# A change to a kernel

A Trainium2 kernel in raw Bass. Each change is traced through the code before it is run; then its result is given, and at the end why.

## The inputs

From the reference program:

~~~python
D_MODEL = 1024
BATCH = 1
SEQ = 2048
DEPTH = 1
CHUNK = 64
HEAD_DIM = 64
ROPE_THETA = 10000.0
EPS = 1e-6
MASK_VALUE = -1e30
BRANCH_W = D_MODEL // 2
N_BRANCH = 3
SWA_HEADS = BRANCH_W // HEAD_DIM
SWA_KV_HEADS = 2
SWA_WINDOW = 128
SWA_WIN_CHUNKS = SWA_WINDOW // CHUNK
DSA_HEADS = BRANCH_W // HEAD_DIM
IDX_HEADS = 4
IDX_DIM = 64
DSA_TOPK_MAX = 256
DSA_QBLOCK = 128
MEM_LEN = 256
MEM_HEADS = 4
MEM_HEAD_DIM = BRANCH_W // MEM_HEADS
A_Q = SWA_HEADS * HEAD_DIM
A_KV = SWA_KV_HEADS * HEAD_DIM
B_Q = DSA_HEADS * HEAD_DIM
B_KV = HEAD_DIM
B_QI = IDX_HEADS * IDX_DIM
B_KI = IDX_DIM
B_WI = IDX_HEADS
C_Q = MEM_HEADS * MEM_HEAD_DIM
GATE_COLS = N_BRANCH * D_MODEL
SPLIT_SIZES = (A_Q, A_KV, A_KV, BRANCH_W,
               B_Q, B_KV, B_KV, B_QI, B_KI, B_WI, BRANCH_W,
               C_Q, BRANCH_W,
               GATE_COLS)
IN_COLS = sum(SPLIT_SIZES)
kernel_name = "hybrid_swa_sink_dsa_memxattn_gated"
_drawn_inputs = setup_inputs
def setup_inputs(seed: int = 0) -> dict:
    key = jax.random.key(seed)
    ks = jax.random.split(key, 12)
    x = jax.random.normal(ks[0], (BATCH, SEQ, D_MODEL), jnp.float32)
    mem = jax.random.normal(ks[1], (BATCH, MEM_LEN, D_MODEL), jnp.float32)
    offsets = jax.random.randint(ks[2], (BATCH, 1), 0, 16, dtype=jnp.int32) * CHUNK
    positions = (jnp.arange(SEQ, dtype=jnp.int32)[None, :] + offsets).astype(jnp.int32)
    g_in = 1.0 + 0.02 * jax.random.normal(ks[3], (DEPTH, D_MODEL), jnp.float32)
    w_in = jax.random.normal(ks[4], (DEPTH, D_MODEL, IN_COLS), jnp.float32) * D_MODEL ** -0.5
    attn_sinks = 0.5 * jax.random.normal(ks[5], (DEPTH, SWA_HEADS), jnp.float32)
    g_mem = 1.0 + 0.02 * jax.random.normal(ks[6], (DEPTH, D_MODEL), jnp.float32)
    w_mem_kv = jax.random.normal(ks[7], (DEPTH, D_MODEL, 2 * BRANCH_W), jnp.float32) * D_MODEL ** -0.5
    w_branch = jax.random.normal(ks[8], (DEPTH, N_BRANCH, BRANCH_W, D_MODEL), jnp.float32) * BRANCH_W ** -0.5
    w_out = jax.random.normal(ks[9], (DEPTH, D_MODEL, D_MODEL), jnp.float32) * D_MODEL ** -0.5
    g_final = 1.0 + 0.02 * jax.random.normal(ks[10], (D_MODEL,), jnp.float32)
    return {'x': x, 'mem': mem, 'positions': positions, 'g_in': g_in, 'w_in': w_in,
            'attn_sinks': attn_sinks, 'g_mem': g_mem, 'w_mem_kv': w_mem_kv,
            'w_branch': w_branch, 'w_out': w_out, 'g_final': g_final}
def setup_inputs(seed=0):
    import zlib
    import numpy as np
    out = dict(_drawn_inputs(seed))
    spreads = {}
    factors = {'g_in': 8.0, 'attn_sinks': 8.0, 'g_mem': 8.0, 'g_final': 2.922}
    for name, (base, spread) in spreads.items():
        noise = np.random.default_rng([zlib.crc32(name.encode()), seed]).standard_normal(out[name].shape)
        drawn = base * np.exp(spread * noise) if base else spread * noise
        out[name] = __import__('jax').numpy.asarray(drawn.astype(out[name].dtype))
    for name, factor in factors.items():
        out[name] = (out[name] * factor).astype(out[name].dtype)
    return out
~~~

## The kernel

This version passes the check below. Parts that the changes do not touch are left out, as marked.

~~~python
from contextlib import ExitStack
import numpy as np
import concourse.bass as bass
from concourse import mybir
F32, F32R, I32 = mybir.dt.float32, mybir.dt.float32r, mybir.dt.int32
ALU = mybir.AluOpType
ACT = mybir.ActivationFunctionType
AX = mybir.AxisListType
P = 128
D, SEQ, MEM = 1024, 2048, 256
KC = D // P
BW = D // 2
BC = BW // P
T = 512
NG = SEQ // T
NT = T // P
CHUNK, HD = 64, 64
# ... lines 18 to 20 left out
MASKED = -1e30
LOWEST = -3.4028234663852886e38
A_Q, A_K, A_V, A_Z = 0, 512, 640, 768
# ... lines 24 to 26 left out
    def __init__(self, kind, role=None, source=None, src=None, which=None, branch=None, g=None, i=None,
                 h=None, m=None, tt=None, of=None, n=None, col=None, kc=None, width=None, moving=None, n_tok=None,
                 first=None, keys=None, chunks=None, groups=None, items=None, parts=None, unit=None,
                 wt=None, u=None, evac=None, used=None, f=None, x=None, y=None, k=None, a=None, tr=None,
                 p=None, before=None, turn_r=None):
        self.kind = kind
        self.role, self.source, self.src, self.which, self.branch, self.g = role, source, src, which, branch, g
        self.i, self.h, self.m, self.tt, self.of, self.col = i, h, m, tt, of, col
        self.kc, self.width, self.moving, self.n_tok, self.first, self.keys = kc, width, moving, n_tok, first, keys
        self.chunks, self.groups, self.items, self.parts, self.unit, self.wt = chunks, groups, items, parts, unit, wt
        self.u, self.evac, self.used, self.f, self.x, self.y = u, evac, used, f, x, y
        self.k, self.a, self.tr, self.p, self.before, self.turn_r, self.n = k, a, tr, p, before, turn_r, n
def order_of_work():
# ... lines 40 to 50 left out
    def unit(role, src, col, kc=KC, width=P, moving="h", n_tok=T, **more):
        st = Step("unit", role=role, src=src, col=col, kc=kc, width=width, moving=moving,
                  n_tok=n_tok, wt=take("wt"), u=take("u"), **more)
        freed(pj_freed, "act", "pj")
        st.evac = pj_freed[-1][1]
        if role in ("kv", "qi", "kiw", "q", "ak", "av", "mv"):
            st.f = take("f")
        if role in ("z", "mk", "cq", "gate"):
# ... lines 59 to 66 left out
    def turned(specs):
        units = []
        for k in range(len(specs) + 2):
            if k < len(specs):
                role, src, col, more = specs[k]
                units.append(unit(role, src, col, **more))
            if k >= 2:
                st = units[k - 2]
                banks = {"kv": 2, "qi": 4, "kiw": 1, "q": 2, "ak": 4}.get(st.role, 0)
                if banks:
                    steps.append(Step("restack", unit=st, tr=take("tr", banks), k=st.k, before=n["stacked"]))
                    n["stacked"] = n["tr"]
            if 1 <= k <= len(specs):
                st = units[k - 1]
                if st.role not in ("av", "mv"):
                    st.k = take("k")
                steps.append(Step("turn", unit=st, tr=take("tr")))
                st.turn_r = steps[-1].tr
# ... lines 85 to 90 left out
    def attention(branch, g):
        if branch == "b":
            items, keys = [(tt, h) for tt in range(NT) for h in range(8)], T * (g + 1)
            chunks = [(c, min(1024, keys - c)) for c in range(0, keys, 1024)]
        else:
# ... lines 96 to 103 stand in the diff
            for c, size in chunks:
                it.chunks.append((c, size, take("s")))
                if branch == "b":
# ... lines 107 to 112 left out
        group.x = n["x"]
# ... lines 114 to 136 left out
    for g in range(NG):
# ... lines 138 to 145 left out
        st = Step("index", g=g, keys=T * (g + 1), parts=[], tr=n["tr"])
        for tt in range(NT):
# ... lines 148 to 160 left out
        attention("c", g)
        branch(2, g)
        for i in range(4):
# ... lines 164 to 170 stand in the diff
        for i in range(4):
            unit("z", "w_in", B_Z + i * P, i=i, g=g, y=n["y"])
        select_bits(g, 10)
        steps.append(Step("select", g=g, keys=T * (g + 1)))
        turned([("q", "w_in", B_Q + i * P, dict(g=g, i=i, of="b")) for i in range(4)])
# ... lines 176 to 182 left out
def hybrid_block(nc, x, mem, positions, g_in, w_in, attn_sinks, g_mem, w_mem_kv, w_branch, w_out,
# ... lines 184 to 194 left out
    with ctx:
        at = [(nc.sbuf_base + 63) // 64 * 64]
        def sb(name, shape, dt=F32, offset=None):
            size = int(np.prod(shape[1:])) * (1 if dt == mybir.dt.uint8 else 4)
            if offset is None:
                offset, at[0] = at[0], at[0] + (size + 31) // 32 * 32
            return nc.alloc_sbuf_tensor_at(name, shape, dt, offset=offset)
        def region(size):
            at[0] += size
            return at[0] - size
        def sem(name):
            return ctx.enter_context(nc.semaphore(name))
# ... lines 207 to 215 stand in the diff
        rows = sb("rows", [P, NT, D], offset=score_at + 2 * SEQ * 4)
        merged_at = region(16384)
# ... lines 218 to 232 stand in the diff
        t2 = sb("t2", [P, T], offset=p_at + 6144)
        stack = sb("stack", [P, 2, 1024], F32R, offset=p_at + 8192)
        rel = sb("rel", [P, 2, 1024], offset=p_at + 8192)
        pt_at = region(8192)
        ptH = sb("ptH", [P, 2, T], F32R, offset=pt_at)
# ... lines 238 to 245 stand in the diff
        wi = sb("wi", [P, NT, 4])
        inv = sb("inv", [P, 32])
        posi, posf = sb("posi", [P, SEQ // P], I32), sb("posf", [P, SEQ // P])
# ... lines 249 to 252 left out
        rden, top, den = (sb(n, [P, 2, NT]) for n in ("rden", "top", "den"))
        snk, esnk, nmx, psum = (sb(n, [P, 2, NT]) for n in ("snk", "esnk", "nmx", "psum"))
        bits = sb("bits", [P, 5, NT], I32)
        ubits, cand, flip, thr, gi = (bits[:, i, :] for i in range(5))
        assert at[0] <= nc.sbuf_usable_end, at[0]
# ... lines 258 to 263 stand in the diff
            return ap.unsqueeze(2).broadcast_to([P, n, 2, HD])
        def tabled(table, n):
            return table[:, :, :].unsqueeze(2).broadcast_to([P, NT, n, 32])
        mKH = memkv[:, 0:1024].rearrange("p (h m) -> p h m", h=4)
        mKL = memkv[:, 1024:2048].rearrange("p (h m) -> p h m", h=4)
        mVH = memkv[:, 2048:3072].rearrange("p (t n) -> p t n", t=2)
        mVL = memkv[:, 3072:4096].rearrange("p (t n) -> p t n", t=2)
        PJ = [ctx.enter_context(nc.psum_tensor(f"PJ{i}", [P, T], F32)) for i in range(2)]
        TR = [ctx.enter_context(nc.psum_tensor(f"TR{i}", [P, T], F32)) for i in range(2)]
        SC = [ctx.enter_context(nc.psum_tensor(f"SC{i}", [P, 1024], F32)) for i in range(2)]
# ... lines 274 to 278 left out
        S = {n: sem(n) for n in names}
# ... lines 280 to 293 left out
        def _(sp):
# ... lines 295 to 308 left out
            for st in steps:
# ... lines 310 to 322 left out
                elif st.kind == "split_m":
                    sp.wait_ge(S["y_lo"], st.y)
                    sp.dma_start(rows[:, :, :], x_v[st.g]).then_inc(S["rows_in"], 16)
                    sp.dma_start(gfin[:, :], g_final.unsqueeze(0).broadcast_to([P, D])).then_inc(S["gfin_in"], 16)
                elif st.kind == "finish":
                    sp.wait_ge(S["out_ready"], st.g + 1)
                    sp.dma_start(out_v[st.g], rows[:, :, :]).then_inc(S["store"], 16)
# ... lines 330 to 334 left out
        def _(pe):
            def transposes(tr, blocks, parts=False):
                if tr >= 2:
                    pe.wait_ge(S["tr_free"], tr - 1)
                for at_col, src in blocks:
                    k, m = src.shape[0], src.shape[1]
                    bank = TR[tr % 2][0:m, at_col:at_col + k]
# ... lines 342 to 351 stand in the diff
                        lhs = qst[:, it.h, it.tt * P:(it.tt + 1) * P]
                        for o in range(0, size, 512):
                            nc.tensor.matmul(bank[:, o:o + 512], lhs, kA[:, c + o:c + o + 512], start=True, stop=False)
                            last = nc.tensor.matmul(bank[:, o:o + 512], lhs, kB[:, c + o:c + o + 512], start=False, stop=True)
                    for tt in range(NT):
                        o = tt * 256
                        tok = slice(tt * P, (tt + 1) * P)
                        if branch == "a":
                            lhs, kv = qst[:, it.h, tok], it.h // 4
                            keys = slice(tt * P, tt * P + 256)
                            nc.tensor.matmul(bank[:, o:o + 256], identR[:, :], wmask[:, 0 if g == 0 and tt == 0 else 1, :],
                                             start=True, stop=False)
                            nc.tensor.matmul(bank[:, o:o + 256], lhs, wkA[:, kv, keys], start=False, stop=False)
                            last = nc.tensor.matmul(bank[:, o:o + 256], lhs, wkB[:, kv, keys], start=False, stop=True)
                        elif branch == "c":
                            qh, ql = qst[:, it.h, tok], qst[:, 4 + it.h, tok]
                            nc.tensor.matmul(bank[:, o:o + 256], qh, mKH[:, it.h, :], start=True, stop=False)
# ... lines 369 to 412 stand in the diff
                if st.kind == "norm":
                    nt = 2 if st.source == "mem" else NT
                    pe.wait_ge(S["scaled"], norms.index(st) + 1)
# ... lines 416 to 418 left out
                elif st.kind == "unit":
                    pe.wait_ge(S["lo_ready"], st.wt + 1)
                    if st.moving == "y":
                        pe.wait_ge(S["y_lo"], st.y)
# ... lines 423 to 449 left out
                elif st.kind == "index":
                    pe.wait_ge(S["tr_free"], st.tr)
                    for tt, h, c, size, s, _ in st.parts:
                        wait_bank(pe, s_freed, s, "s")
                        for o in range(0, size, 512):
                            for i in range(2):
                                last = nc.tensor.matmul(SC[s % 2][:, o:o + 512], qst[:, 4 * i + h, tt * P:(tt + 1) * P],
                                                        kiS[:, c + o:c + o + 512], start=(i == 0), stop=(i == 1))
                        last.then_inc(S["s_full"], 1)
                elif st.kind == "attention":
                    if st.branch == "c":
                        pe.wait_ge(S["mixed"], st.x)
                        if st.g:
# ... lines 463 to 477 stand in the diff
                        tt, half = divmod(j, 2)
                        transposes(st.tr + j, [(m * P, ob[:, 4 * half + m, tt * P:(tt + 1) * P]) for m in range(4)])
        @block.scalar
        def _(act):
            def split_hi(wt):
# ... lines 483 to 486 left out
                nc.scalar.activation(tile_of(wH, un), tile_of(raw, un), ACT.Copy).then_inc(S["hi_ready"], 1)
            n_squares = [0]
            def squares(tiles, src, junk):
                for t in range(tiles):
# ... lines 491 to 493 left out
                    nc.scalar.activation(junk[:, :], src[:, t, :], ACT.Square,
                                         accum_out=ssq[:, t:t + 1]).then_inc(S["squared"], 1)
            def root(n, tiles):
                act.wait_ge(S["var_ready"], n)
                nc.scalar.activation(rstd[:, 0:tiles], var[:, 0:tiles], ACT.Sqrt).then_inc(S["rooted"], 1)
# ... lines 499 to 508 stand in the diff
                    bank = SC[it.chunks[0][2] % 2]
                    for tt in range(NT):
                        cols = slice(tt * 256, tt * 256 + 256)
# ... lines 512 to 524 stand in the diff
            split_hi(1)
            for st in steps:
# ... lines 527 to 539 left out
                elif st.kind == "norm":
                    nt = 2 if st.source == "mem" else NT
                    for k in range(KC):
                        act.wait_ge(S["tr_full"], st.tr + k + 1)
                        nc.scalar.activation(hH[:, k, 0:nt * P], TR[(st.tr + k) % 2][:, 0:nt * P], ACT.Copy,
                                             scale=gcol[:, 0 if st.source == "mem" else 1, k:k + 1]).then_inc(S["h_hi"], 1)
                elif st.kind == "unit":
# ... lines 547 to 568 left out
                    elif st.role == "gate":
                        nc.scalar.activation(sg[:, st.x % 2, :], bank, ACT.Sigmoid).then_inc(S["act_pj"], 1)
                    elif st.role == "up":
                        nc.scalar.activation(ub[:, (st.x + 1) % 2, :], PJ[(st.u + 1) % 2][:, :], ACT.Copy).then_inc(S["act_pj"], 1)
                    elif st.role == "out":
                        nc.scalar.activation(ob[:, st.m, :], bank, ACT.Copy).then_inc(S["act_pj"], 1)
                elif st.kind == "turn":
                    turn_r.append(st.tr)
                elif st.kind == "restack":
                    un = st.unit
                    act.wait_ge(S["roped"], st.k + 1)
                    if st.k:
                        act.wait_ge(S["tr_full"], st.before)
# ... lines 582 to 584 left out
                    else:
                        last = nc.scalar.activation(stack_view(0, nh), twice(t1_heads(nh), NT * nh), ACT.Copy)
                    last.then_inc(S["stack_hi"], 1)
                elif st.kind == "index":
                    for tt, h, c, size, s, n in st.parts:
                        act.wait_ge(S["s_full"], s + 1)
                        if n >= 2:
                            act.wait_ge(S["rel_used"], n - 1)
# ... lines 593 to 605 stand in the diff
                elif st.kind == "split_m":
                    act.wait_ge(S["mixed"], st.x)
                    for half in range(2):
                        nc.scalar.activation(hH[:, 4 * half:4 * half + 4, :], merged[:, 4 * half:4 * half + 4, :],
                                             ACT.Copy).then_inc(S["m_hi"], 1)
# ... lines 611 to 616 left out
        def _(pool):
            done = [0]
            def link(ins):
                done[0] += 1
                ins.then_inc(S["pool_step"], 1)
                pool.wait_ge(S["pool_step"], done[0])
            def split_lo(wt):
# ... lines 624 to 633 stand in the diff
            link(nc.gpsimd.memset(wmask[0:64, :, 192:256].bitcast(F32), MASKED))
            link(nc.gpsimd.memset(wmask[64:128, :, 0:128].bitcast(F32), MASKED))
# ... lines 636 to 645 stand in the diff
                if st.kind == "unit":
                    if st.wt + 2 < len(units):
# ... lines 648 to 651 left out
                    if st.role == "mk":
                        nc.gpsimd.tensor_tensor(mKL[:, st.h, :], b, mKH[:, st.h, :].bitcast(F32), ALU.subtract).then_inc(S["mixed"], 1)
                    elif st.role == "cq":
                        nc.gpsimd.tensor_tensor(qst[:, 4 + st.i, :], b, qst[:, st.i, :].bitcast(F32), ALU.subtract).then_inc(S["mixed"], 1)
                    elif st.role == "z":
# ... lines 657 to 660 left out
                        nc.gpsimd.tensor_tensor(zs[:, st.i, :], a, b, ALU.mult).then_inc(S["mixed"], 1)
                    elif st.role == "up":
                        for half in range(2):
# ... lines 664 to 666 left out
                            if st.first:
                                nc.gpsimd.tensor_tensor(sum_m, a, b, ALU.mult).then_inc(S["mixed"], 1)
# ... lines 669 to 671 left out
                elif st.kind == "restack":
# ... lines 673 to 675 left out
                    hi = stack_view(0, nh).bitcast(F32)
                    if un.role in ("q", "kiw"):
                        last = nc.gpsimd.tensor_tensor(stack_view(0, nh)[:, :, 1, :], t1_heads(nh), hi[:, :, 0, :], ALU.subtract)
                    else:
                        last = nc.gpsimd.tensor_tensor(stack_view(1, nh), twice(t1_heads(nh), NT * nh), hi, ALU.subtract)
                    last.then_inc(S["stack_lo"], 1)
# ... lines 682 to 688 stand in the diff
                    pool.wait_ge(S["y_hi"], st.y + 1)
                    nc.gpsimd.tensor_tensor(ysL[:, :, :], zs[:, :, :], ysH[:, :, :].bitcast(F32), ALU.subtract).then_inc(S["y_lo"], 1)
                elif st.kind == "split_m":
                    for half in range(2):
                        pool.wait_ge(S["m_hi"], 2 * st.g + half + 1)
                        ms = slice(4 * half, 4 * half + 4)
                        last = nc.gpsimd.tensor_tensor(hL[:, ms, :], merged[:, ms, :], hH[:, ms, :].bitcast(F32), ALU.subtract)
                    last.then_inc(S["m_lo"], 1)
        @block.vector
        def _(dve):
            done = [0]
            def link(ins):
                done[0] += 1
                ins.then_inc(S["dve_step"], 1)
                dve.wait_ge(S["dve_step"], done[0])
            TT, TS, STT = nc.vector.tensor_tensor, nc.vector.tensor_scalar, nc.vector.scalar_tensor_tensor
# ... lines 705 to 720 left out
            def tables(g):
# ... lines 722 to 729 left out
                for i in range(2):
# ... lines 731 to 739 left out
                    TS(folded, folded, 3.1415925, -3.1415925, ALU.min, ALU.max).then_inc(S["ang_ready"], 1)
            def rope(un, tr, k):
                bank = TR[tr % 2]
                dve.wait_ge(S["tr_full"], tr + 1)
                cols = bank[:, 0:NT * P].rearrange("p (t c) -> p t c", t=NT)
                nh = 1 if un.role in ("kv", "kiw") else 2
                if k:
# ... lines 747 to 755 stand in the diff
                src4 = cols[:, :, 0:nh * HD].rearrange("p t (n c) -> p t n c", c=32)
                t1v = t1[:, 0:NT * nh * HD].rearrange("p (t n c) -> p t n c", t=NT, c=32)
                t2v = t2[:, 0:NT * nh * HD].rearrange("p (t n c) -> p t n c", t=NT, c=32)
                TT(t1v, src4, tabled(cos, n), ALU.mult)
# ... lines 760 to 766 left out
                TT(a[:, :, 1, :], a[:, :, 1, :], b[:, :, 1, :], ALU.add).then_inc(S["roped"], 1)
            def put(tr, dst):
                dve.wait_ge(S["tr_full"], tr + 1)
                nc.vector.tensor_copy(dst, TR[tr % 2][:, :]).then_inc(S["tr_free"], 1)
            def window_values(un, tr):
                dve.wait_ge(S["tr_full"], tr + 1)
                if un.role == "av":
                    dst = wv[:, HD + 2 * P:HD + 10 * P].rearrange("p (n c) -> p n c", c=P)
                    src = TR[tr % 2][:, :].rearrange("p (n c) -> p n c", c=HD)
                    hi, lo = dst[:, :, 0:HD], dst[:, :, HD:P]
                else:
                    src = TR[tr % 2][:, 0:MEM].rearrange("p (n c) -> p n c", c=P)
                    hi, lo = (m[:, :, un.h * P:(un.h + 1) * P] for m in (mVH, mVL))
                link(nc.vector.tensor_copy(hi, src))
                TT(lo, src, hi.bitcast(F32), ALU.subtract).then_inc(S["tr_free"], 1)
            def masked(it, i):
# ... lines 783 to 789 stand in the diff
                    dve.wait_ge(S["dve_s"], s_freed[s][1])
                    highest = top[:, a, 0:1]
                    if i:
                        link(TT(highest, highest, top[:, a, 1:2], ALU.max))
                    TS(nmx[:, a, 0:1], highest, -HD ** -0.5, None, ALU.mult).then_inc(S["p_sub"], 1)
            def maxima(it, branch):
                a, s = it.a % 2, it.chunks[0][2]
                dve.wait_ge(S["s_full"], s + 1)
                sc = SC[s % 2][:, :].rearrange("p (t c) -> p t c", t=NT)
                link(nc.vector.tensor_reduce(top[:, a, :], sc, AX.X, ALU.max))
                if branch == "a":
                    link(TS(top[:, a, :], top[:, a, :], HD ** -0.5, sink[:, it.h:it.h + 1], ALU.mult, ALU.max))
                    link(TS(nmx[:, a, :], top[:, a, :], -1.0, None, ALU.mult))
# ... lines 803 to 816 stand in the diff
                    sums = den[:, a, :]
                nc.vector.reciprocal(rden[:, a, :], sums).then_inc(S["rden_ready"], 1)
            def turned_lo(it, j):
                tr, p = it.tr + j, it.p + j
                dve.wait_ge(S["pt_hi"], p + 1)
                TT(ptL[:, p % 2, :], TR[tr % 2][:, :], ptH[:, p % 2, :].bitcast(F32), ALU.subtract).then_inc(S["tr_free"], 1)
            def gated(it, branch):
                dve.wait_ge(S["pv_done"], it.p + it.groups)
                if branch == "c":
                    rows, tile, tok = slice(0, P), it.h, slice(0, T)
                else:
# ... lines 828 to 833 stand in the diff
                link(STT(thr, flip, -2 ** 31, bits_in, ALU.bitwise_or, ALU.bitwise_xor))
            def counts(keys, compare):
                for b in range(NT):
                    link(TS(above[:, 0:keys], score[:, b, 0:keys], thr.bitcast(F32)[:, b:b + 1], 0.0, compare, ALU.add,
                            accum_out=cnt[:, b:b + 1]))
# ... lines 839 to 869 left out
            dve.wait_ge(S["consts"], 1)
            link(nc.vector.tensor_copy(posf[:, :], posi[:, :]))
            for st in steps:
                if st.kind == "prepare":
# ... lines 874 to 877 left out
                    last.then_inc(S["scaled"], 1)
                    if st.source == "x":
                        tables(st.g)
                elif st.kind == "norm":
                    n, nt = norms.index(st), 2 if st.source == "mem" else NT
                    for k in range(KC):
                        dve.wait_ge(S["h_hi"], n * KC + k + 1)
                        STT(hL[:, k, 0:nt * P], TR[(st.tr + k) % 2][:, 0:nt * P],
                            gcol[:, 0 if st.source == "mem" else 1, k:k + 1], hH[:, k, 0:nt * P].bitcast(F32),
                            ALU.mult, ALU.subtract).then_inc(S["tr_free"], 1)
                elif st.kind == "turn":
# ... lines 889 to 898 stand in the diff
                        rope(un, st.tr, un.k)
                elif st.kind == "restack":
                    un = st.unit
                    tok = slice(un.g * T, (un.g + 1) * T)
# ... lines 903 to 914 left out
                elif st.kind == "index":
                    for tt, h, c, size, s, m in st.parts:
# ... lines 917 to 926 left out
                        if h == 3 and c + size == st.keys:
                            link(bar(st.g, tt, st.keys, LOWEST))
                elif st.kind == "bit":
                    threshold_bit(st.keys, st.i)
                elif st.kind == "select":
# ... lines 932 to 963 stand in the diff
                        tt, half = divmod(j, 2)
                        dve.wait_ge(S["tr_full"], st.tr + j + 1)
                        row = rows[:, tt, half * T:(half + 1) * T]
                        TT(row, TR[(st.tr + j) % 2][:, :], row, ALU.add).then_inc(S["tr_free"], 1)
                    inverse_rms(NT)
                    dve.wait_ge(S["gfin_in"], 16 * (st.g + 1))
                    for t in range(NT):
                        last = STT(rows[:, t, :], rows[:, t, :], rstd[:, t:t + 1], gfin[:, :], ALU.mult, ALU.mult)
                    last.then_inc(S["out_ready"], 1)
# ... lines 973 to 989 left out
~~~

## The check

Each version is built for the chip and then run in the instruction-level simulator with its race detector on. The run must end, and the outputs must be finite and agree with the reference within bounds. A version can fail by a data race, a semaphore race, a deadlock, NaN or inf, wrong values, a read of memory that it has not written, or a refusal by the build. The simulator fills memory that was never written with NaN and refuses most reads of bytes that still belong to an earlier tile.

## Change 1, to the kernel above

~~~diff
--- before.py
+++ after.py
@@ -96,8 +96,11 @@
             items, keys = [(None, h) for h in range(4 if branch == "c" else 8)], 256
             chunks = [(0, NT * 256)]
         group = Step("attention", branch=branch, g=g, keys=keys, items=[])
+        group.n = min(4, 3 * SEQ // keys) if branch == "b" else 2
         for tt, h in items:
             it = Step("item", tt=tt, h=h, a=take("a"), u=take("u"), chunks=[])
+            it.i = len(group.items) % group.n
+            it.keys = keys
             freed(pj_freed, "dve", "pj")
             it.used = pj_freed[-1][1]
             it.n = take("b_items" if branch == "b" else "ac_items")
@@ -164,7 +167,7 @@
             unit("z", "w_in", A_Z + i * P, i=i, g=g, y=n["y"])
             if i % 2:
                 select_bits(g, 1)
-        turned([("ak", "w_in", A_K, dict(g=g)), ("av", "w_in", A_V, dict(g=g))]
+        turned([("ak", "w_in", A_K, dict(g=g, y=n["y"])), ("av", "w_in", A_V, dict(g=g))]
                + [("q", "w_in", A_Q + i * P, dict(g=g, i=i, of="a")) for i in range(4)])
         attention("a", g)
         branch(0, g)
@@ -207,9 +210,8 @@
         hH, hL = sb("hH", [P, KC, T], F32R), sb("hL", [P, KC, T], F32R)
         raw, wH, wL = (sb(n, [P, 2, KC, P], d) for n, d in (("raw", F32), ("wH", F32R), ("wL", F32R)))
         kA, kB, kiS = (sb(n, [P, SEQ], F32R) for n in ("kA", "kB", "kiS"))
-        vS = sb("vS", [P, HD + SEQ // P * P], F32R)
-        wkA, wkB = sb("wkA", [P, 2, P + T], F32R), sb("wkB", [P, 2, P + T], F32R)
-        wv = sb("wv", [P, HD + (NT + 1) * 2 * P], F32R)
+        vS = sb("vS", [P, SEQ // P, 3, HD], F32R)
+        ckA, ckB, cv = (sb(n, [P, 2, P], F32R) for n in ("ckA", "ckB", "cv"))
         score_at = region(NT * SEQ * 4)
         score = sb("score", [P, NT, SEQ], offset=score_at)
         squared_rows = sb("squared_rows", [P, D], offset=score_at + SEQ * 4)
@@ -218,15 +220,18 @@
         merged = sb("merged", [P, KC, T], offset=merged_at)
         ob = sb("ob", [P, KC, T], offset=merged_at)
         memkv = sb("memkv", [P, 4096], F32R, offset=merged_at)
-        ysH, ysL = sb("ysH", [P, BC, T], F32R), sb("ysL", [P, BC, T], F32R)
+        ys_at = region(16384)
+        ysH, ysL = sb("ysH", [P, BC, T], F32R, ys_at), sb("ysL", [P, BC, T], F32R, ys_at + 8192)
+        wkA, wkB = (sb(n, [P, 2, P + T], F32R, ys_at + o) for n, o in (("wkA", 0), ("wkB", 5120)))
+        wv = sb("wv", [P, HD + (NT + 1) * 2 * P], F32R, ys_at + 10240)
         zs_at = region(8192)
         zs = sb("zs", [P, BC, T], offset=zs_at)
         gfin = sb("gfin", [P, D], offset=zs_at)
         qst_at = region(16384)
         qst = sb("qst", [P, 8, T], F32R, offset=qst_at)
         junk = sb("junk", [P, D], offset=qst_at)
-        p_at = region(16384)
-        prob = sb("prob", [P, 2, SEQ], offset=p_at)
+        p_at = region(3 * SEQ * 4)
+        prob = sb("prob", [P, 3, SEQ], offset=p_at)
         xs = sb("xs", [P, NT, D], offset=p_at)
         fT = sb("fT", [P, 2, T], offset=p_at)
         t1 = sb("t1", [P, T], offset=p_at + 4096)
@@ -238,8 +243,10 @@
         ptL = sb("ptL", [P, 2, T], F32R, offset=pt_at + 4096)
         sg = sb("sg", [P, 2, T], offset=pt_at)
         ub = sb("ub", [P, 2, T], offset=pt_at + 4096)
-        ident = sb("ident", [P, P])
-        above = sb("above", [P, SEQ], mybir.dt.uint8)
+        above_at = region(SEQ)
+        above = sb("above", [P, SEQ], mybir.dt.uint8, offset=above_at)
+        made = sb("made", [P, P], offset=above_at)
+        rsum = sb("rsum", [P, 2 * P], offset=above_at + 512)
         cos, sin = sb("cos", [P, NT, 32]), sb("sin", [P, NT, 32])
         wmask = sb("wmask", [P, 2, 256], F32R)
         identR = sb("identR", [P, P], F32R)
@@ -258,6 +265,9 @@
         ang, turns, folded = (score[:, 0, i * 128:(i + 1) * 128].rearrange("p (t j) -> p t j", t=NT) for i in range(3))
         def t1_heads(nh):
             return t1[:, 0:NT * nh * HD].rearrange("p (n c) -> p n c", c=HD)
+        def held(it, branch, of=None):
+            size = it.keys if branch == "b" else SEQ
+            return prob[:, :, :].rearrange("p a c -> p (a c)")[:, it.i * size:it.i * size + (it.keys if branch == "b" else 1024)]
         def stack_view(which, nh):
             return stack[:, which, 0:NT * nh * P].rearrange("p (n a c) -> p n a c", a=2, c=HD)
         def twice(ap, n):
@@ -342,10 +352,10 @@
                     if parts:
                         last = nc.tensor.transpose(bank.bitcast(F32R), src, identR[0:k, 0:k])
                     else:
-                        last = nc.tensor.transpose(bank, src, ident[0:k, 0:k])
+                        last = nc.tensor.transpose(bank, src, identR[0:k, 0:k].bitcast(F32))
                 last.then_inc(S["tr_full"], 1)
-            def scores(it, branch, g):
-                for c, size, s in it.chunks:
+            def scores(it, branch, g, chunks=(0, 1)):
+                for c, size, s in [it.chunks[i] for i in chunks if i < len(it.chunks)]:
                     wait_bank(pe, s_freed, s, "s")
                     bank = SC[s % 2]
                     if branch == "b":
@@ -369,44 +379,43 @@
                             nc.tensor.matmul(bank[:, o:o + 256], qh, mKL[:, it.h, :], start=False, stop=False)
                             last = nc.tensor.matmul(bank[:, o:o + 256], ql, mKH[:, it.h, :], start=False, stop=True)
                     last.then_inc(S["s_full"], 1)
-            def values(it, branch):
-                slot = prob[:, it.a % 2, :]
-                pe.wait_ge(S["p_ready" if branch == "b" else "p_ready_ac"], it.n + 1)
-                for j in range(it.groups + 1):
-                    if j < it.groups:
-                        if branch == "b":
-                            cols = [(4 * j + i) * P for i in range(4)]
-                        else:
-                            cols = [tt * 256 + j * P for tt in range(NT)]
-                        transposes(it.tr + j, [(i * P, slot[:, c:c + P]) for i, c in enumerate(cols)])
-                    if j >= 1:
-                        products(it, branch, j - 1)
+            def turned(it, branch, j):
+                slot = held(it, branch)
+                if j == 0:
+                    if branch == "b":
+                        pe.wait_ge(S["p_exp"], it.a + 1)
+                    else:
+                        pe.wait_ge(S["p_ready_ac"], it.n + 1)
+                if branch == "b":
+                    cols = [(4 * j + i) * P for i in range(4)]
+                else:
+                    cols = [tt * 256 + j * P for tt in range(NT)]
+                transposes(it.tr + j, [(i * P, slot[:, c:c + P]) for i, c in enumerate(cols)])
             def products(it, branch, j):
                 if j == 0:
                     wait_bank(pe, pj_freed, it.u, "pj")
                 pe.wait_ge(S["tr_free"], it.tr + j + 1)
                 H, L = ptH[:, (it.p + j) % 2, :], ptL[:, (it.p + j) % 2, :]
                 bank, odd = PJ[it.u % 2], it.h % 2
-                rows = P if odd or branch == "c" else HD
                 end = j == it.groups - 1
-                if branch == "c":
-                    vh, vl = mVH[:, j, it.h * P:(it.h + 1) * P], mVL[:, j, it.h * P:(it.h + 1) * P]
-                    for i, (v, p) in enumerate(((vh, H), (vl, H), (vh, L))):
-                        last = nc.tensor.matmul(bank[:, :], v, p, start=(j == 0 and i == 0), stop=(end and i == 2))
-                else:
-                    for b in range(4):
-                        if branch == "b":
-                            src, base, col = vS, (4 * j + b) * P, 0
-                        else:
-                            src, base, col = wv, ((b + j) * 2 + it.h // 4) * P, b * P
-                        vh = src[:, base:base + P] if odd else src[:, HD + base:2 * HD + base]
-                        vl = src[:, HD + base:HD + base + P] if odd else src[:, 2 * HD + base:3 * HD + base]
-                        p = slice(b * P, (b + 1) * P)
-                        for i, (v, pr) in enumerate(((vh, H), (vl, H), (vh, L))):
-                            last = nc.tensor.matmul(bank[0:rows, col:col + P], v, pr[:, p],
-                                                    start=(j == 0 and b == 0 and i == 0),
-                                                    stop=(end and i == 2 and (branch == "a" or b == 3)),
-                                                    skip_group_check=True)
+                for b in range(1 if branch == "c" else 4):
+                    p = slice(b * P, (b + 1) * P)
+                    if branch == "c":
+                        vh, vl = mVH[:, j, it.h * P:(it.h + 1) * P], mVL[:, j, it.h * P:(it.h + 1) * P]
+                        col, p = slice(0, T), slice(0, T)
+                    elif branch == "b":
+                        v = vS[:, 4 * j + b, :, :].rearrange("p a c -> p (a c)")
+                        vh, vl = v[:, 0:P], v[:, P:P + HD]
+                        col = slice(0, P)
+                    else:
+                        base, col = ((b + j) * 2 + it.h // 4) * P, p
+                        vh = wv[:, base:base + P] if odd else wv[:, HD + base:2 * HD + base]
+                        vl = wv[:, HD + base:HD + base + P] if odd else wv[:, 2 * HD + base:3 * HD + base]
+                    last_block = end and (branch != "b" or b == 3)
+                    for i, (v, pr) in enumerate(((vh, H), (vl, H), (vh, L))):
+                        m = HD if (branch == "a" and not odd) or (branch == "b" and i == 1) else P
+                        last = nc.tensor.matmul(bank[0:m, col], v, pr[:, p], start=(j == 0 and b == 0 and i == 0),
+                                                stop=(last_block and i == 2), skip_group_check=True)
                 last.then_inc(S["pv_done"], 1)
             pe.wait_ge(S["consts"], 1)
             for st in steps:
@@ -463,15 +472,20 @@
                             pe.wait_ge(S["mem_in"], 16 * st.g)
                     else:
                         pe.wait_ge(S["tr_free"], st.items[0].tr)
-                    n_items = len(st.items)
-                    scores(st.items[0], st.branch, st.g)
-                    scores(st.items[1], st.branch, st.g)
-                    for i, it in enumerate(st.items):
-                        if st.branch != "b" and i + 2 < n_items:
-                            scores(st.items[i + 2], st.branch, st.g)
-                        values(it, st.branch)
-                        if st.branch == "b" and i + 2 < n_items:
-                            scores(st.items[i + 2], st.branch, st.g)
+                    items, branch = st.items, st.branch
+                    scores(items[0], branch, st.g)
+                    scores(items[1], branch, st.g)
+                    behind = None
+                    for i, it in enumerate(items):
+                        for j in range(it.groups):
+                            turned(it, branch, j)
+                            if behind:
+                                products(behind[0], branch, behind[1])
+                            behind = (it, j)
+                            if i + 2 < len(items):
+                                scores(items[i + 2], branch, st.g, [c for c in range(2) if min(2 * c, it.groups - 1) == j])
+                    if behind:
+                        products(behind[0], branch, behind[1])
                 elif st.kind == "finish":
                     pe.wait_ge(S["act_pj"], st.evac)
                     for j in range(2 * NT):
@@ -499,10 +513,10 @@
             def exps(it, branch, keys):
                 act.wait_ge(S["p_sub"], it.a + 1)
                 scale = (P if branch == "c" else HD) ** -0.5
-                slot = prob[:, it.a % 2, :]
+                slot = held(it, branch)
                 if branch == "b":
-                    nc.scalar.activation(slot[:, 0:keys], slot[:, 0:keys], ACT.Exp, bias=nmx[:, it.a % 2, 0:1],
-                                         scale=scale, accum_out=psum[:, it.a % 2, 0:1]).then_inc(S["p_exp"], 1)
+                    nc.scalar.activation(slot, slot, ACT.Exp, bias=nmx[:, it.a % 2, 0:1],
+                                         scale=scale).then_inc(S["p_exp"], 1)
                 else:
                     if branch == "a":
                         nc.scalar.activation(esnk[:, it.a % 2, :], snk[:, it.a % 2, :], ACT.Exp)
@@ -512,13 +526,12 @@
                         last = nc.scalar.activation(slot[:, cols], bank[:, cols], ACT.Exp, bias=nmx[:, it.a % 2, tt:tt + 1],
                                                     scale=scale, accum_out=psum[:, it.a % 2, tt:tt + 1])
                     last.then_inc(S["p_exp"], 1)
-            def turned_hi(it):
-                for j in range(it.groups):
-                    tr, p = it.tr + j, it.p + j
-                    act.wait_ge(S["tr_full"], tr + 1)
-                    if p >= 2:
-                        act.wait_ge(S["pv_done"], p - 1)
-                    nc.scalar.activation(ptH[:, p % 2, :], TR[tr % 2][:, :], ACT.Copy).then_inc(S["pt_hi"], 1)
+            def turned_hi(it, j):
+                tr, p = it.tr + j, it.p + j
+                act.wait_ge(S["tr_full"], tr + 1)
+                if p >= 2:
+                    act.wait_ge(S["pv_done"], p - 1)
+                nc.scalar.activation(ptH[:, p % 2, :], TR[tr % 2][:, :], ACT.Copy).then_inc(S["pt_hi"], 1)
             turn_r = []
             n_prepared = n_root = 0
             split_hi(0)
@@ -593,13 +606,15 @@
                         nc.scalar.activation(rel[:, n % 2, 0:size], SC[s % 2][:, 0:size], ACT.Relu).then_inc(S["act_s"], 1)
                 elif st.kind == "attention":
                     act.wait_ge(S["mixed"], st.x)
-                    ahead = 1 if st.branch == "b" else 2
-                    for it in st.items[:ahead]:
+                    items, b = st.items, st.branch == "b"
+                    ahead = 1 if b else 2
+                    for it in items[:ahead]:
                         exps(it, st.branch, st.keys)
-                    for i, it in enumerate(st.items):
-                        turned_hi(it)
-                        if i + ahead < len(st.items):
-                            exps(st.items[i + ahead], st.branch, st.keys)
+                    for i, it in enumerate(items):
+                        for j in range(it.groups):
+                            turned_hi(it, j)
+                            if j == min(1, it.groups - 1) and i + ahead < len(items):
+                                exps(items[i + ahead], st.branch, st.keys)
                 elif st.kind == "split_y":
                     act.wait_ge(S["dve_pj"], st.used)
                     nc.scalar.activation(ysH[:, :, :], zs[:, :, :], ACT.Copy).then_inc(S["y_hi"], 1)
@@ -624,10 +639,10 @@
                 un = units[wt]
                 pool.wait_ge(S["hi_ready"], wt + 1)
                 nc.gpsimd.tensor_tensor(tile_of(wL, un), tile_of(raw, un), tile_of(wH, un).bitcast(F32), ALU.subtract).then_inc(S["lo_ready"], 1)
-            link(nc.gpsimd.memset(ident[:, :], 0.0))
-            link(nc.gpsimd.affine_select(out=ident[:, :], in_=ident[:, :], compare_op=ALU.not_equal, fill=1.0,
+            link(nc.gpsimd.memset(made[:, :], 0.0))
+            link(nc.gpsimd.affine_select(out=made[:, :], in_=made[:, :], compare_op=ALU.not_equal, fill=1.0,
                                          base=0, pattern=[[-1, P]], channel_multiplier=1))
-            link(nc.gpsimd.tensor_copy(identR[:, :], ident[:, :]))
+            link(nc.gpsimd.tensor_copy(identR[:, :], made[:, :]))
             link(nc.gpsimd.memset(wmask[:, :, :].bitcast(F32), 0.0))
             link(nc.gpsimd.memset(wmask[0:64, 0, 0:128].bitcast(F32), MASKED))
             link(nc.gpsimd.memset(wmask[0:64, 1, 0:64].bitcast(F32), MASKED))
@@ -636,10 +651,10 @@
             freq = np.power(np.float32(THETA), -np.arange(32, dtype=np.float32) * 2 / HD).astype(np.float32)
             for j in range(32):
                 link(nc.gpsimd.memset(inv[:, j:j + 1], float(freq[j])))
-            link(nc.gpsimd.memset(vS[:, 0:HD].bitcast(F32), 0.0))
-            link(nc.gpsimd.memset(wv[:, 0:HD + 2 * P].bitcast(F32), 0.0))
-            link(nc.gpsimd.memset(wkA[:, :, 0:P].bitcast(F32), 0.0))
-            nc.gpsimd.memset(wkB[:, :, 0:P].bitcast(F32), 0.0).then_inc(S["consts"], 1)
+            link(nc.gpsimd.memset(vS[:, :, 1, :].bitcast(F32), 1.0))
+            for carried in (ckA, ckB, cv):
+                last = nc.gpsimd.memset(carried[:, :, :].bitcast(F32), 0.0)
+            last.then_inc(S["consts"], 1)
             split_lo(0)
             split_lo(1)
             for st in steps:
@@ -682,7 +697,7 @@
                 elif st.kind == "attention" and st.branch != "b":
                     for it in st.items:
                         pool.wait_ge(S["rden_ready"], it.n + 1)
-                        pr = prob[:, it.a % 2, 0:1024].rearrange("p (t c) -> p t c", t=NT)
+                        pr = held(it, st.branch).rearrange("p (t c) -> p t c", t=NT)
                         nc.gpsimd.tensor_tensor(pr, pr, rden[:, it.a % 2, :].unsqueeze(2).broadcast_to([P, NT, 256]),
                                                 ALU.mult).then_inc(S["p_ready_ac"], 1)
                 elif st.kind == "split_y":
@@ -747,9 +762,9 @@
                     dve.wait_ge(S["stack_hi"], k)
                     dve.wait_ge(S["stack_lo"], k)
                 if un.role == "kv":
-                    dst = vS[:, HD + un.g * T:HD + (un.g + 1) * T].rearrange("p (t c) -> p t c", t=NT)
-                    link(nc.vector.tensor_copy(dst[:, :, 0:HD], cols[:, :, HD:P]))
-                    TT(dst[:, :, HD:P], cols[:, :, HD:P], dst[:, :, 0:HD].bitcast(F32), ALU.subtract)
+                    hi, lo = (vS[:, un.g * NT:(un.g + 1) * NT, part, :] for part in (0, 2))
+                    link(nc.vector.tensor_copy(hi, cols[:, :, HD:P]))
+                    TT(lo, cols[:, :, HD:P], hi.bitcast(F32), ALU.subtract)
                 elif un.role == "kiw":
                     TS(wi[:, :, :], cols[:, :, HD:HD + 4], 2.0 ** -4, None, ALU.mult)
                 n = 2 * nh
@@ -783,7 +798,7 @@
                 a = it.a % 2
                 c, size, s = it.chunks[i]
                 dve.wait_ge(S["s_full"], s + 1)
-                nc.vector.tensor_tensor_reduce(prob[:, a, c:c + size], SC[s % 2][:, 0:size],
+                nc.vector.tensor_tensor_reduce(held(it, "b")[:, c:c + size], SC[s % 2][:, 0:size],
                                                score[:, it.tt, c:c + size], 1.0, LOWEST, ALU.add,
                                                ALU.max, top[:, a, i:i + 1]).then_inc(S["dve_s"], 1)
                 if i + 1 == len(it.chunks):
@@ -803,14 +818,9 @@
                     TS(snk[:, a, :], nmx[:, a, :], sink[:, it.h:it.h + 1], None, ALU.add).then_inc(S["p_sub"], 1)
                 else:
                     TS(nmx[:, a, :], top[:, a, :], -P ** -0.5, None, ALU.mult).then_inc(S["p_sub"], 1)
-            def reciprocals(it, branch, keys):
+            def reciprocals(it, branch):
                 a = it.a % 2
                 dve.wait_ge(S["p_exp"], it.a + 1)
-                if branch == "b":
-                    link(nc.vector.reciprocal(rden[:, a, 0:1], psum[:, a, 0:1]))
-                    slot = prob[:, a, 0:keys]
-                    TS(slot, slot, rden[:, a, 0:1], None, ALU.mult).then_inc(S["p_ready"], 1)
-                    return
                 sums = psum[:, a, :]
                 if branch == "a":
                     link(TT(den[:, a, :], sums, esnk[:, a, :], ALU.add))
@@ -828,6 +838,12 @@
                     rows, tile = slice(HD * (it.h % 2), HD * (it.h % 2) + HD), it.h // 2
                     tok = slice(0, T) if it.tt is None else slice(it.tt * P, (it.tt + 1) * P)
                 z = zs[rows, tile, tok]
+                if branch == "b":
+                    bank = PJ[it.u % 2]
+                    link(nc.vector.reciprocal(rsum[0:HD, 0:P], bank[HD:P, 0:P]))
+                    link(TT(rsum[rows, P:2 * P], bank[0:HD, 0:P], rsum[0:HD, 0:P], ALU.mult))
+                    TT(z, z, rsum[rows, P:2 * P], ALU.mult).then_inc(S["dve_pj"], 1)
+                    return
                 TT(z, PJ[it.u % 2][rows, 0:tok.stop - tok.start], z, ALU.mult).then_inc(S["dve_pj"], 1)
             def as_float(bits_in):
                 link(TS(flip, bits_in, 31, 0x7FFFFFFF, ALU.arith_shift_right, ALU.bitwise_xor))
@@ -889,10 +905,13 @@
                     un = st.unit
                     if un.role == "kv":
                         dve.wait_ge(S["sin_ready"], 2 * un.g + 2)
-                    if un.role == "ak" and un.g:
-                        nc.vector.tensor_copy(wkA[:, :, 0:P], wkA[:, :, T:T + P].bitcast(F32))
-                        nc.vector.tensor_copy(wkB[:, :, 0:P], wkB[:, :, T:T + P].bitcast(F32))
-                        nc.vector.tensor_copy(wv[:, HD:HD + 2 * P], wv[:, HD + NT * 2 * P:HD + (NT + 1) * 2 * P].bitcast(F32))
+                    if un.role == "ak":
+                        dve.wait_ge(S["y_lo"], un.y)
+                        dve.wait_ge(S["tr_full"], st.tr + 1)
+                        nc.vector.tensor_copy(wkA[:, :, 0:P], ckA[:, :, :].bitcast(F32))
+                        nc.vector.tensor_copy(wkB[:, :, 0:P], ckB[:, :, :].bitcast(F32))
+                        nc.vector.tensor_copy(wv[:, HD:HD + 2 * P], cv[:, :, :].rearrange("p a c -> p (a c)").bitcast(F32))
+                        nc.vector.memset(wv[:, 0:HD].bitcast(F32), 0.0)
                     if un.role in ("av", "mv"):
                         window_values(un, st.tr)
                     else:
@@ -932,32 +951,34 @@
                     select(st.g, st.keys)
                 elif st.kind == "attention":
                     dve.wait_ge(S["mixed"], st.x)
-                    items = st.items
-                    if st.branch == "b":
-                        for c in range(len(items[0].chunks)):
-                            masked(items[0], c)
-                        for i, it in enumerate(items):
-                            reciprocals(it, "b", st.keys)
-                            for j in range(it.groups):
-                                turned_lo(it, j)
-                                if i + 1 < len(items):
-                                    if j == 0:
-                                        masked(items[i + 1], 0)
-                                    if len(it.chunks) == 2 and j == it.groups // 2:
-                                        masked(items[i + 1], 1)
-                            gated(it, "b")
-                    else:
-                        maxima(items[0], st.branch)
-                        maxima(items[1], st.branch)
-                        reciprocals(items[0], st.branch, None)
-                        for i, it in enumerate(items):
-                            if i + 2 < len(items):
-                                maxima(items[i + 2], st.branch)
-                            if i + 1 < len(items):
-                                reciprocals(items[i + 1], st.branch, None)
-                            for j in range(it.groups):
-                                turned_lo(it, j)
-                            gated(it, st.branch)
+                    items, branch = st.items, st.branch
+                    def front(i, c):
+                        if i < len(items) and c < len(items[i].chunks):
+                            if branch == "b":
+                                masked(items[i], c)
+                            else:
+                                maxima(items[i], branch)
+                    for i in range(2):
+                        front(i, 0)
+                        front(i, 1)
+                    if branch != "b":
+                        reciprocals(items[0], branch)
+                    for i, it in enumerate(items):
+                        if branch != "b" and i + 1 < len(items):
+                            reciprocals(items[i + 1], branch)
+                        for j in range(it.groups):
+                            turned_lo(it, j)
+                            if j == 0 and i:
+                                gated(items[i - 1], branch)
+                            for c in range(2):
+                                if min(2 * c + 1, it.groups - 1) == j:
+                                    front(i + 2, c)
+                    if branch == "a":
+                        nc.vector.tensor_copy(ckA[:, :, :], wkA[:, :, T:T + P].bitcast(F32))
+                        nc.vector.tensor_copy(ckB[:, :, :], wkB[:, :, T:T + P].bitcast(F32))
+                        nc.vector.tensor_copy(cv[:, :, :].rearrange("p a c -> p (a c)"),
+                                              wv[:, HD + NT * 2 * P:HD + (NT + 1) * 2 * P].bitcast(F32))
+                    gated(items[-1], branch)
                 elif st.kind == "finish":
                     dve.wait_ge(S["rows_in"], 16 * (st.g + 1))
                     for j in range(2 * NT):
~~~

### Trace

1. Hunks, in the diff's order.
- Items get a slot `it.i` modulo `group.n` (`min(4, 3 * SEQ // keys)` or 2) and `it.keys`.
- The ak unit carries `y`.
- `vS` becomes hi, ones, lo. `wkA`, `wkB` and `wv` move onto `ysH`/`ysL`, with carries `ckA`, `ckB`, `cv`.
- `prob` grows to three rows of SEQ. `made` and `rsum` lie on `above`, and `ident` goes. `held` picks slots.
- PE: `identR` serves all transposes, `scores` takes chunks, `values` splits into `turned` and `products`, and products lag one turn.
- ACT: branch b exponentials lose the accumulator, and `turned_hi` is per j.
- Pool: new memsets, and `held`.
- DVE: kv writes, no b reciprocals, `gated` divides, ak restores carries, a new attention loop.

2. Space. Removed: 5120+5120+5376 for the window tiles and 512 for `ident`, 16128 in all. Added: 3072 for carries, 12288-8448=3840 for `vS`, 8192 for `prob`, 15104 in all. Net is -1024 bytes, so the assertion cannot newly fail. Within the alias, `wv` ends at 10240+5376=15616, below 16384. `rsum` ends at 512+1024=1536, below 2048.

3. Slots in b. Keys 512, 1024, 1536 give n=4, and 2048 gives 3. The extents are 2048, 4096, 6144 and 6144 elements, all inside 6144. For a and c, two slots of 2048 use 1024 each, which `held` returns, so the Pool view of 4 by 256 matches.

4. Does `front(i + 2, c)` overwrite a live slot? The worst case is n=3, where item i+2 takes item i-1's slot. DVE reaches it in item i at j=1, after `turned_lo` for all of item i-1. Each of those waited `pt_hi`, which followed `tr_full`, so the transposes had finished. Items i and i+1 hold the other two slots.

5. Does it overwrite `nmx[a % 2]` before `exps(i)` reads it? DVE has passed `turned_lo(i, 0)`. Its chain is `p_exp` to PE, `tr_full` to ACT, `pt_hi` to DVE, so the exponential is complete. In a and c, `reciprocals` also waits `p_exp`.

6. Chunk order with keys 2048, groups 4. PE issues chunk 0 of item i+2 at j=0 and chunk 1 at j=2. DVE consumes them at j=1 and j=3. With groups 3 DVE consumes at 1 and 2. With one group everything falls at j=0. The numbering s stays in item and chunk order, so `s_full` and `dve_s` counts keep their meaning. PE's chunk 0 of i+2 needs chunk 0 of i+1 freed, which DVE did in item i-1.

7. Deadlock by hand at g=0, b, groups 1. PE: turned(0), scores(2), turned(1), products(0), scores(3), turned(2), products(1). ACT: exps(0), hi(0), exps(1), hi(1), exps(2). DVE: front 0, 1, lo(0), front(2), lo(1), gated(0), front(3). `gated(0)` needs products(0), which needs `tr_free` from lo(0) and comes after turned(1). That needs exps(1), whose `p_sub` came from the opening fronts. hi(2) needs `pv_done` from products(0), which is issued before turned(2). Nothing circles. At the end, `products(behind...)` precedes the final `gated`.

8. Deadlock in a and c, groups 2. DVE opens with maxima 0, 1 and reciprocals 0. Item i begins with reciprocals(i+1), whose exps was issued in item i-1 after hi(i-1,1). That needs `p_sub` from front(i+1) at item i-1, j=1, already done. scores(i+2) waits for exps(i) to free the bank, also earlier. exps(i+2) overwrites item i's slot after hi(i,1) waited for the last transpose. The middle trip closes the same way, and in the last two trips i+2 and i+1 fall off the list.

9. PJ banks. products(i,0) waits for the bank of u-2, freed by gated(i-2) inside item i-1. DVE's gated(i-1) reads the other bank from the one being filled. No bank collision appears.

10. Aliased window tiles: who still reads `ysH`/`ysL` when ak writes? Pool reads `ysH`, covered by `dve.wait_ge(S["y_lo"], un.y)`. PE reads both in branch 2's up matmuls. These precede the ak transpose on PE, and `dve.wait_ge(S["tr_full"], st.tr + 1)` is met after it. The Trainium skill's "TensorE: Matmul & The Clock Gate" page says matmuls complete in program order, so those reads are over.

11. The opposite direction: ACT's split_y writes `ysH` over `wkA`. It waits `dve_pj` at `st.used`. The copies to `ckA`, `ckB`, `cv` stand before `gated(items[-1])`, whose increment comes later on the same strict FIFO queue, and that gate waited for all products, hence for PE's reads. The line setting `st.used` is left out; gate order is unchanged, so its count still names the last gate.

12. First use of the carries: the Pool memsets zero them before `consts`. Only the last one increments, but each Q7 core runs its own share in sequence, and the increment needs all eight cores. `wv[:, 0:HD]` is zeroed again by DVE per group. The odd heads' low rows take other finite columns, as the old layout did. Nothing is read unwritten.

13. Denominator. Stationary hi|ones gives rows 0:64 values and 64:128 sums. H and L both pass through `vh`, so the sum is of H+L. `vl`, with m=64, touches the lower rows only. The start matmul covers all 128 rows, clearing all four quadrants of the bank. kv writes parts 0 and 2 only, so the ones survive. The maximum element's exponential is 1, so the sum is at least about 1: no division by zero.

14. Operands in `gated`. The reciprocal reads PSUM partitions 64:128 and writes SBUF 0:64. The next TT has one PSUM and one SBUF input, both at 0, and writes `rows`. The last has both SBUF inputs at `rows`, so the mixed-quadrant hazard on the "VectorE: DVE Perf Modes" page is absent; that page models outputs with their own start quadrant. Both intermediate results are linked. Reuse of `rsum` by the next item follows a linked reciprocal.

15. `rsum` and `above` are touched by DVE alone after `consts`; `made` is finished by the linked copy to `identR`. The 0/1 identity is exact in float32r, and the bitcast keeps every transpose operand F32. Lines that might name `ident` elsewhere are left out.

16. Region under `prob`. At g=0 the b slots lie on `fT`, `t1`, `t2`; at g=1 on the stack too. DVE's final put waits `tr_full` for the stack transposes, after ACT and Pool read `t1`. The reload of `xs` is in left-out lines. Bytes past 16384 belong to `prob` only.

17. Weighing: no fault was found in slots, counts, banks or aliases. The riskiest new access is ak's write into the `ys` bytes, closed by the `tr_full` wait in the turn branch. Residual risk lies in the shifted-partition writes and the unseen lines. The forecast is a pass.

Verdict before the run: it passes the check (chance of passing: 84 in 100).

### Result

The version passed the check.

## Why change 1 passed

A near version failed with a data race:

~~~text
RaceCondition: Single-core race (core 0)
WRITE(wkA_69) without proper synchronization with prior op READ(ysH_67) which is Pool instruction #92, but this WRITE is only synchronized with Pool instructions through #91.
Prior Instruction I-24163 :  PL TensorTensor wait:S[y_hi]>=1 out=[dt.float32r@ysL_68_set:[[2048, 128], [1, 2048]]] in=[dt.float32@zs_72_set:[[2048, 128], [1, 2048]], dt.float32@ysH_67_set:[[2048, 128], [1, 2048]]] op=AluOpType.subtract  update:S[y_lo]++1
Current Instruction I-26002 : DVE TensorCopy wait:S[dve_step]>=165 out=[dt.float32r@wkA_69_set:[[1280, 128], [640, 2], [1, 128]]] in=[dt.float32@ckA_58_set:[[256, 128], [1, 256]]] 
~~~

From that version to this one:

~~~diff
--- before.py
+++ after.py
@@ -168,5 +168,5 @@
             if i % 2:
                 select_bits(g, 1)
-        turned([("ak", "w_in", A_K, dict(g=g)), ("av", "w_in", A_V, dict(g=g))]
+        turned([("ak", "w_in", A_K, dict(g=g, y=n["y"])), ("av", "w_in", A_V, dict(g=g))]
                + [("q", "w_in", A_Q + i * P, dict(g=g, i=i, of="a")) for i in range(4)])
         attention("a", g)
@@ -907,4 +907,6 @@
                         dve.wait_ge(S["sin_ready"], 2 * un.g + 2)
                     if un.role == "ak":
+                        dve.wait_ge(S["y_lo"], un.y)
+                        dve.wait_ge(S["tr_full"], st.tr + 1)
                         nc.vector.tensor_copy(wkA[:, :, 0:P], ckA[:, :, :].bitcast(F32))
                         nc.vector.tensor_copy(wkB[:, :, 0:P], ckB[:, :, :].bitcast(F32))
~~~

The riskiest edit puts `wkA`, `wkB` and `wv` on the bytes of `ysH` and `ysL`. At "ak", DVE copies the carries into them before `rope`, while earlier work may still read the old contents.

The near version had no wait there. Its message names the pair: I-24163, the Pool subtract that reads `ysH` and updates `y_lo`, against I-26002, the DVE `TensorCopy` into `wkA`. DVE was ordered with Pool only through #91, one short of #92. The added `dve.wait_ge(S["y_lo"], un.y)`, with `y=n["y"]` on the unit, waits for that very increment.

The second added wait, `dve.wait_ge(S["tr_full"], st.tr + 1)`, covers PE: the branch matmuls that read these bytes likely stand before the ak transpose (their lines are partly left out), and matmuls complete in program order by the TensorE page. A version with only the first wait was not run, so the message does not prove the second necessary.

The rule comes from the message and the code: a write by DVE, ACT or Pool to a name laid over another tile's bytes needs a wait or an explicit drain that covers every old reader and writer of the bytes it writes. In the starting kernel `wkA` had its own bytes, so no such pair existed.

The way back holds too. The carries are saved before `gated(items[-1])`, whose `dve_pj` increment comes later on DVE, and ACT waits for `dve_pj` before it writes `ysH`.

The trace in hindsight. The forecast was right. Step 10 decided it: it asked who still reads the `ys` bytes and found both waits; the near run confirms the Pool half. Step 15 is false in "the bitcast keeps every transpose operand F32": only the `else` branch does, while the `parts` branch still calls `nc.tensor.transpose(bank.bitcast(F32R), src, identR[0:k, 0:k])`. The other counts hold on recount: 16128 bytes removed, 15104 added, slot extents 2048, 4096, 6144 and 6144. Steps 10, 11, 15 and 16 rested partly on left-out lines: the up units, `st.used`, other uses of `ident`, the `xs` reload. The pass settles in the simulator the doubt about shifted-partition writes in `gated`; for the chip it settles nothing.

To carry over. When a change lays tiles over bytes that had another owner, list each engine that still reads or writes the old name and find a wait in front of the first new write that covers each one, here Pool, and ACT's write of `ysH` before it, through `y_lo` and PE through `tr_full`.
